# A change to a kernel

A Trainium2 kernel in Tile for eight cores. Each change is traced through the code before it is run; then its result is given, and at the end why.

## The inputs

From the reference program:

~~~python
D_MODEL = 1024
BATCH = 1
SEQ = 512
DEPTH = 2
A_HEADS = 4
A_HEAD_DIM = 256
A_WIDTH = A_HEADS * A_HEAD_DIM
A_CHUNK = 64
CONV_WIDTH = 4
B_GROUPS = 4
B_GROUP_DIM = 256
B_WIDTH = B_GROUPS * B_GROUP_DIM
POOL_WINDOWS = (2, 4, 8, 16)
C_HEADS = 16
C_HEAD_DIM = 64
C_WIDTH = C_HEADS * C_HEAD_DIM
KV_RANK = 256
IDX_HEADS = 4
IDX_DIM = 64
TOP_K_MAX = 256
Q_BLOCK = 128
NUM_BUCKETS = 32
MAX_DISTANCE = 128
EPS = 1e-6
N_EVEN = (DEPTH + 1) // 2
N_ODD = DEPTH // 2
EVEN_SPLITS = (A_WIDTH, A_WIDTH, A_WIDTH, A_WIDTH, A_WIDTH, 2 * A_HEADS, B_WIDTH, B_WIDTH)
EVEN_IN = sum(EVEN_SPLITS)
ODD_SPLITS = (C_WIDTH, KV_RANK, IDX_HEADS * IDX_DIM, IDX_DIM, IDX_HEADS, C_WIDTH)
ODD_IN = sum(ODD_SPLITS)
kernel_name = 'hybrid_mlstm_pool_dsa_gated'
_drawn_inputs = setup_float32
def setup_float32(seed: int = 0) -> dict:
    key = jax.random.key(0)
    ks = jax.random.split(key, 20)
    nrm = jax.random.normal
    f32 = jnp.float32
    b_i = 0.1 * nrm(ks[4], (N_EVEN, A_HEADS), f32)
    b_f = jnp.linspace(3.0, 6.0, A_HEADS, dtype=f32)[None] + 0.1 * nrm(ks[5], (N_EVEN, A_HEADS), f32)
    return {
        'x': nrm(ks[0], (BATCH, SEQ, D_MODEL), f32),
        'e_norm': 1.0 + 0.02 * nrm(ks[1], (N_EVEN, D_MODEL), f32),
        'e_w_in': nrm(ks[2], (N_EVEN, D_MODEL, EVEN_IN), f32) * D_MODEL ** -0.5,
        'e_conv': nrm(ks[3], (N_EVEN, CONV_WIDTH, 2 * A_WIDTH), f32) * CONV_WIDTH ** -0.5,
        'e_b_if': jnp.concatenate([b_i, b_f], axis=-1),
        'e_g_head': 1.0 + 0.02 * nrm(ks[6], (N_EVEN, A_HEADS, A_HEAD_DIM), f32),
        'e_w_pool': nrm(ks[7], (N_EVEN, B_GROUPS, B_GROUP_DIM, B_GROUP_DIM), f32) * B_GROUP_DIM ** -0.5,
        'e_s_pool': 1.0 + 0.02 * nrm(ks[8], (N_EVEN, B_WIDTH), f32),
        'e_w_out': nrm(ks[9], (N_EVEN, A_WIDTH + B_WIDTH, D_MODEL), f32) * (A_WIDTH + B_WIDTH) ** -0.5,
        'o_norm': 1.0 + 0.02 * nrm(ks[10], (N_ODD, D_MODEL), f32),
        'o_w_in': nrm(ks[11], (N_ODD, D_MODEL, ODD_IN), f32) * D_MODEL ** -0.5,
        'o_g_kv': 1.0 + 0.02 * nrm(ks[12], (N_ODD, KV_RANK), f32),
        'o_w_uk': nrm(ks[13], (N_ODD, KV_RANK, C_WIDTH), f32) * KV_RANK ** -0.5,
        'o_w_uv': nrm(ks[14], (N_ODD, KV_RANK, C_WIDTH), f32) * KV_RANK ** -0.5,
        'o_g_q': 1.0 + 0.02 * nrm(ks[15], (N_ODD, C_HEAD_DIM), f32),
        'o_g_k': 1.0 + 0.02 * nrm(ks[16], (N_ODD, C_HEAD_DIM), f32),
        'o_w_out': nrm(ks[17], (N_ODD, C_WIDTH, D_MODEL), f32) * C_WIDTH ** -0.5,
        'rel_bias': 0.5 * nrm(ks[18], (NUM_BUCKETS, C_HEADS), f32),
    }
def setup_float32(seed=0):
    import zlib
    import numpy as np
    out = dict(_drawn_inputs(seed))
    spreads = {}
    factors = {'e_norm': 2.727,
     'e_g_head': 5.667,
     'e_s_pool': 6.663,
     'o_norm': 5.295,
     'o_g_kv': 8.0,
     'o_g_q': 8.0,
     'o_g_k': 8.0}
    for name, (base, spread) in spreads.items():
        noise = np.random.default_rng([zlib.crc32(name.encode()), seed]).standard_normal(out[name].shape)
        drawn = base * np.exp(spread * noise) if base else spread * noise
        out[name] = __import__('jax').numpy.asarray(drawn.astype(out[name].dtype))
    for name, factor in factors.items():
        out[name] = (out[name] * factor).astype(out[name].dtype)
    return out
def setup_inputs():
    return {k: jnp.asarray(v).astype(jnp.bfloat16) for k, v in setup_float32(0).items()}
~~~

## The kernel

This version passes the check below. Parts that the changes do not touch are left out, as marked.

~~~python
import math
from contextlib import ExitStack
import ml_dtypes
import numpy as np
import concourse.bass as bass
from concourse import mybir
from concourse.libnrt import (
    TRN2_NUM_CORES_PER_NODE,
    PhysicalAddress,
    get_dma_mask_from_physical,
    logical_to_physical_core_id,
)
# ... lines 13 to 20 left out
BF = mybir.dt.bfloat16
FH = mybir.dt.float16
# ... lines 23 to 31 left out
def pair_exchange(tc, out, in_):
    with tc.collective(replica_groups=G, shared_outs=[out], sems=2) as cc:
        arrived, passed = cc.sems
        sig = cc.remote_sem_update_broadcast(passed).ins
        for arm in tc.SwitchCoreId([mybir.EngineType.Pool]):
            node = arm.node_id_4 & 1
            me = arm.pa.phys % NODE
# ... lines 39 to 43 left out
            mask = get_dma_mask_from_physical(me, peer)
            assert bin(mask).count("1") == 16
            pa = PhysicalAddress.from_phys(peer)
            cc.remote_dma_fused([
                bass.RemoteDMATransfer(
                    dma_engine_mask=mask,
                    srcs=[in_],
                    dsts=[bass.Dst(out, rid=pa.rid, pnc=pa.pnc, write_sem=arrived.sem)],
                    alu_op=bass.HOSTGEN_ALU_COPY,
# ... lines 53 to 56 left out
def _tables():
# ... lines 58 to 70 left out
    matb = np.ascontiguousarray(np.stack([rev, iia, iib, itop, blk], 1)).astype(bf)
# ... lines 72 to 92 left out
    return ident.astype(bf), matf, matb, onehot.astype(bf), pcore
def kernel(tc, ins, outs):
    nc = tc.nc
    V, A, P, T, SY = nc.vector, nc.scalar, nc.gpsimd, nc.tensor, nc.sync
    ds = bass.ds
# ... lines 98 to 104 left out
    ftab = nc.dram_tensor("ftab", [16, 1024], BF)
    vD = nc.dram_tensor("vD", [512, 1024], FH)
    pid = nc.sync.partition_id()
    ENG = {mybir.EngineType.PE, mybir.EngineType.Activation, mybir.EngineType.DVE}
    with ExitStack() as st:
        st.enter_context(tc.manual_schedule(engines=ENG))
        cp = st.enter_context(tc.sbuf_pool(name="cp", bufs=1))
        wout = cp.tile([128, 16, 1024], BF, name="wout")
        owin = cp.tile([128, 8, 2628], BF, name="owin")
        BT = cp.tile([128, 8, 512], BF, name="BT")
        identb = cp.tile([128, 128], BF, name="identb")
        identh = cp.tile([128, 128], FH, name="identh")
        matb = cp.tile([128, 5, 128], BF, name="matb")
        matf = cp.tile([128, 3, 128], F32, name="matf")
        onesf = cp.tile([128, 128], F32, name="onesf")
        onesb = cp.tile([128, 128], BF, name="onesb")
# ... lines 121 to 125 left out
        xown = cp.tile([128, 1024], BF, name="xown")
        acc = cp.tile([128, 512], F32, name="acc")
        ydA = cp.tile([128, 8, 130], BF, name="ydA")
        ydB = cp.tile([128, 8, 128], BF, name="ydB")
        identf, tri, iif = matf[:, 0, :], matf[:, 1, :], matf[:, 2, :]
        blk = matb[:, 4, :]
        pp = st.enter_context(tc.psum_pool(name="pp", bufs=1))
        turn_ = [0]
# ... lines 134 to 139 stand in the diff
            tj = s0.enter_context(tc.sbuf_pool(name="tj", bufs=2))
            def big():
                return tp.tile([128, 512], F32, tag="big", name="big")
            prow0 = lp.tile([8, 128], BF, name="prow0")
            prow = lp.tile([22, 128], BF, name="prow")
            xs = lp.tile([128, 4, 1024], BF, name="xs")
# ... lines 146 to 153 stand in the diff
            pdst = lp.tile([128, 4, 512], BF, name="pdst")
            usrc = lp.tile([128, 2, 512], BF, name="usrc")
            udst = lp.tile([128, 2, 512], BF, name="udst")
            ysA = lp.tile([128, 8, 130], BF, name="ysA")
            ysB = lp.tile([128, 8, 128], BF, name="ysB")
            warm = psrc[:, 0, :]
            V.memset(psrc[:, 0, :], 0.0)
            x3 = ins["x"][0].rearrange("(j p) d -> p j d", p=128)
            w3 = ins["e_w_in"][0].rearrange("(k p) n -> p k n", p=128)
            wo3 = ins["e_w_out"][0].rearrange("(k p) n -> p k n", p=128)
            ow3 = ins["o_w_in"][0].rearrange("(k p) n -> p k n", p=128)
            def wload(i, base):
                SY.dma_start(out=win[i][:], in_=w3[:, :, ds(base + pid * 128, 128)])
            def after(t, probe):
                P.tensor_copy(out=t, in_=probe)
            SY.dma_start(out=xs[:, 0, :], in_=x3[:, 0, :])
            SY.dma_start(out=identb[:], in_=d_ident[:, :])
# ... lines 171 to 177 stand in the diff
            SY.dma_start(out=prow[4:8, :], in_=ins["e_conv"][0][:, ds(1024 + pid * 128, 128)])
            P.memset(mhalf[:], -0.5)
            P.dma_start(out=bif[:], in_=ins["e_b_if"][0].partition_broadcast(128))
            P.dma_start(out=prow[8:9, :], in_=ins["e_g_head"].rearrange("a h d -> a (h d)"))
            P.dma_start(out=prow[9:10, :], in_=ins["e_s_pool"][:, :])
            P.dma_start(out=prow[10:18, :], in_=ins["o_norm"][0].rearrange("(k p) -> k p", p=128))
            P.dma_start(out=prow[20:22, :], in_=ins["o_g_kv"][0].rearrange("(k p) -> k p", p=128))
            for i in range(2):
                P.dma_start(out=prow[18:19, i * 64:(i + 1) * 64], in_=ins["o_g_q"][:, :])
# ... lines 187 to 199 stand in the diff
            SY.dma_start(out=wp_[:, 0, :], in_=wpl[ds((pid % 2) * 128, 128), :])
            SY.dma_start(out=wp_[:, 1, :], in_=wpl[ds(128 - (pid % 2) * 128, 128), :])
# ... lines 202 to 214 stand in the diff
                junk = tj.tile([128, 1024], BF, tag="junk", name="junk")
                A.activation(junk[:], xs[:, j, :], AF.Square, accum_out=ssx[:, j:j + 1])
            def vsquare(j):
                junk = tj.tile([128, 1024], BF, tag="junk", name="junk")
                V.tensor_tensor_reduce(out=junk[:], in0=xs[:, j, :], in1=xs[:, j, :], op0=ALU.mult, op1=ALU.add,
                                       scale=1.0, scalar=0.0, accum_out=ssx[:, j:j + 1])
# ... lines 221 to 223 left out
            pst = ps([128, 8], BF)
            T.transpose(pst[:], prow0[:], identb[0:8, 0:8])
            V.tensor_copy(out=prm0[:], in_=pst[:])
            def xT(k):
                pt = ps([128, 512], BF)
                for j in range(4):
                    T.transpose(pt[:, j * 128:(j + 1) * 128], xs[:, j, k * 128:(k + 1) * 128], identb[:])
                A.activation(xhi[:, k, :], pt[:], AF.Copy, scale=prm0[:, k:k + 1])
                V.scalar_tensor_tensor(out=xlo[:, k, :], in0=pt[:], scalar=prm0[:, k:k + 1], in1=xhi[:, k, :],
                                       op0=ALU.mult, op1=ALU.subtract)
            def projk(p, i, k):
                T.matmul(p[:], lhsT=win[i][:, k, :], rhs=xhi[:, k, :], start=(k == 0), stop=False)
                T.matmul(p[:], lhsT=win[i][:, k, :], rhs=xlo[:, k, :], start=False, stop=(k == 7))
            def proj(i):
                p = ps([128, 512])
# ... lines 239 to 253 stand in the diff
            gat8 = lp.tile([128, 4, 8], F32, name="gat8")
            gat = lp.tile([128, 4, 2], F32, name="gat")
            half = lp.tile([128, 2], F32, name="half")
# ... lines 257 to 259 left out
            ub = lp.tile([128, 520], F32, name="ub")
            sa = lp.tile([128, 520], F32, name="sa")
            sb = lp.tile([128, 520], F32, name="sb")
# ... lines 263 to 268 stand in the diff
            for k in range(4):
                xT(k)
                if k == 2:
# ... lines 272 to 297 stand in the diff
            V.tensor_reduce(out=gat[:], in_=gat8[:].rearrange("p j (a h) -> p j a h", a=2), axis=AX.X, op=ALU.add)
            fg = gat[:, :, 1]
            A.activation(ab[:], fg, AF.Abs)
            A.activation(ab[:], ab[:], AF.Exp, scale=-1.0)
            A.activation(ab[:], ab[:], AF.Ln, bias=1.0)
            def evac(p, cb, i):
                V.tensor_tensor(out=cb[:, 8:520], in0=p[:], in1=rsB[:], op=ALU.mult)
                c = big()
                A.activation(c[:], cb[:, 8:520], AF.Copy, scale=prm[:, 4 * i + 3:4 * i + 4])
# ... lines 307 to 310 left out
            def tanh(c):
                th = big()
                A.activation(th[:], c[:], AF.Tanh, scale=0.5)
                return th
            def silu_mul(c, th):
                s2 = big()
                V.scalar_tensor_tensor(out=s2[:], in0=th[:], scalar=1.0, in1=c[:], op0=ALU.add, op1=ALU.mult)
                return s2
            def silu_hi(s2, i):
                A.activation(psrc[:, 2 * i, :], s2[:], AF.Copy, scale=(1.0 if i == 0 else 1.0 / 64))
            def silu_lo(s2, i):
                V.scalar_tensor_tensor(out=psrc[:, 2 * i + 1, :], in0=s2[:], scalar=(1.0 if i == 0 else 1.0 / 64),
                                       in1=psrc[:, 2 * i, :], op0=ALU.mult, op1=ALU.subtract)
            cq = evac(pq, cbq, 0)
            A.preload_act_table_set("exp_and_others")
            V.scalar_tensor_tensor(out=lf[:], in0=fg, scalar=0.0, in1=ab[:], op0=ALU.min, op1=ALU.subtract)
            V.tensor_copy(out=pre[:, 1:2], in_=lf[:, 0:1])
            V.tensor_tensor(out=pre[:, 2:3], in0=lf[:, 0:1], in1=lf[:, 1:2], op=ALU.add)
            V.tensor_tensor(out=pre[:, 3:4], in0=pre[:, 2:3], in1=lf[:, 2:3], op=ALU.add)
            pk_ = ps([128, 512])
            for k in range(3):
                projk(pk_, 1, k)
            pB = ps([128, 4])
            T.matmul(pB[:], lhsT=tri, rhs=lf[:], start=True, stop=False)
            T.matmul(pB[:], lhsT=onesf[:], rhs=pre[:], start=False, stop=True)
# ... lines 336 to 349 stand in the diff
            for j in range(3):
                tap(ck, cbk, 1, j)
            tk = tanh(ck)
            silu_lo(s2q, 0)
            MB = lp.tile([128, 512], F32, name="MB")
            V.tensor_tensor_scan(out=MB[:], data0=pa[:], data1=mhalf[:, 0:1].to_broadcast([128, 512]), initial=0.0, op0=ALU.max, op1=ALU.max)
# ... lines 356 to 400 stand in the diff
            for gi, sh in enumerate((2, 4, 8)):
                V.scalar_tensor_tensor(out=nxt[:, 8:520], in0=cur[:, 8 - sh:520 - sh], scalar=pcore[:, gi:gi + 1],
                                       in1=cur[:, 8:520], op0=ALU.mult, op1=ALU.add)
                cur, nxt = nxt, cur
            pl_ = big()
            V.scalar_tensor_tensor(out=pl_[:], in0=cur[:, 8:520], scalar=pcore[:, 5:6], in1=ub[:, 8:520],
                                   op0=ALU.mult, op1=ALU.subtract)
            V.tensor_tensor(out=cur[:, 8:24], in0=cur[:, 8:24], in1=pcore[:, 6:22], op=ALU.mult)
            V.tensor_tensor(out=pl_[:, 0:16], in0=cur[:, 8:24], in1=ub[:, 8:24], op=ALU.subtract)
            A.copy(out=usrc[:, 0, :], in_=pl_[:])
            V.tensor_tensor(out=usrc[:, 1, :], in0=pl_[:], in1=usrc[:, 0, :], op=ALU.subtract)
            pair_exchange(tc, udst[:], usrc[:])
            after(wout[0:1, 0, 0:1], udst[0:1, 0, 0:1])
            SY.dma_start(out=wout[:, 0:8, :], in_=wo3[:, 0:8, :])
            V.tensor_tensor(out=mcol[:], in0=pM[:], in1=bcol[:], op=ALU.add)
            A.activation(em[:], mcol[:], AF.Exp, scale=-2.0)
            def gate(p, name):
                z = big()
                V.tensor_tensor(out=z[:], in0=p[:], in1=rsB[:], op=ALU.mult)
                th = big()
                A.activation(th[:], z[:], AF.Tanh, scale=0.5)
# ... lines 422 to 425 left out
            for j in range(4):
                w = 512 - 128 * j
                t0 = 128 * j
                p = ps([128, w])
                n = 0
                for src in (psrc, pdst):
                    for (ki, qi) in ((2, 0), (2, 1), (3, 0)):
                        T.matmul(p[:], lhsT=src[:, ki, t0:t0 + 128], rhs=src[:, qi, t0:512], start=(n == 0),
                                 stop=(n == 5))
                        n += 1
                wf = big()
                V.tensor_tensor(out=wf[:, 0:w], in0=p[:], in1=DT[j][:], op=ALU.mult)
                wh = lp.tile([128, w], BF, name="wh%d" % j)
                wl = lp.tile([128, w], BF, name="wl%d" % j)
                A.copy(out=wh[:], in_=wf[:, 0:w])
# ... lines 441 to 447 stand in the diff
            V.tensor_tensor(out=osc[:], in0=po[:], in1=rsB[:], op=ALU.mult)
            tho = lp.tile([128, 512], F32, name="tho")
            A.activation(tho[:], osc[:], AF.Tanh, scale=0.5)
            pY = ps([128, 512])
            n = 0
            for i, src in enumerate((usrc, udst)):
                for b in range(2):
                    T.matmul(pY[:], lhsT=wp_[:, i, :], rhs=src[:, b, :], start=(n == 0), stop=(n == 3))
                    n += 1
            yb = big()
            V.scalar_tensor_tensor(out=yb[:], in0=pY[:], scalar=half[:, 1:2], in1=szb[:], op0=ALU.mult, op1=ALU.mult)
            def put(y, dst):
                yv = y[:].rearrange("p (s f) -> p s f", s=8)
                A.copy(out=dst[:, :, 0:64], in_=yv)
                V.tensor_tensor(out=dst[:, :, 64:128], in0=yv, in1=dst[:, :, 0:64], op=ALU.subtract)
            put(yb, ysB)
            tile_mesh_alltoall_device(tc, ydB[:], ysB[:], replica_groups=G)
            after(owin[0:1, 0, 0:1], ydB[0:1, 0, 0:1])
            SY.dma_start(out=owin[:, :, 0:1024], in_=ow3[:, :, 0:1024])
            pza = proj(5)
            pQ = ps([128, 4])
            for i in range(4):
                for j in range(i + 1):
                    for wi_, ww in enumerate((WH, WL)):
                        T.matmul(pQ[:, i:i + 1], lhsT=ww[j][:, (i - j) * 128:(i - j + 1) * 128], rhs=onesb[:, 0:1],
                                 start=(j == 0 and wi_ == 0), stop=(j == i and wi_ == 1))
            pN = ps([128, 512])
            n = 0
            for j in range(4):
                for (vv, ww) in ((vhi, WH), (vlo, WH), (vhi, WL)):
# ... lines 478 to 484 left out
            sq = big()
            A.activation(sq[:], ho[:], AF.Square)
# ... lines 487 to 492 stand in the diff
            V.scalar_tensor_tensor(out=ysA[:, :, 128:130].bitcast(F32).rearrange("p (j a) o -> p j (a o)", a=2),
# ... lines 494 to 512 stand in the diff
            P.tensor_tensor(out=ctile[:], in0=ctile[:], in1=io[:], op=ALU.add)
        with ExitStack() as s1:
            lp = s1.enter_context(tc.sbuf_pool(name="mp", bufs=1))
            tp = s1.enter_context(tc.sbuf_pool(name="mt", bufs=2))
# ... lines 517 to 526 stand in the diff
            P.memset(qbd[:], 0.0)
            g2 = lp.tile([128, 1], F32, name="g2")
            P.tensor_tensor(out=g2[:], in0=prm[:, 18:19], in1=prm[:, 19:20], op=ALU.mult)
            P.tensor_scalar(out=g2[:], in0=g2[:], scalar1=0.125, scalar2=None, op0=ALU.mult)
            xf = lp.tile([128, 4, 2, 64], F32, name="xf")
            xn = lp.tile([128, 4, 2, 128], BF, name="xn")
            xnh = lp.tile([128, 4, 2, 64], FH, name="xnh")
            ss1 = lp.tile([128, 1], F32, name="ss1")
            rs1 = lp.tile([128, 1], F32, name="rs1")
            with ExitStack() as s2:
                pst = ps([128, 8])
                T.matmul(pst[:], lhsT=pcore[:, 30:158], rhs=ydA[:, :, 128:130].bitcast(F32).rearrange("p r o -> p (r o)"),
# ... lines 539 to 541 left out
                P.tensor_tensor(out=hsc[:], in0=hsc[:], in1=mhalf[:], op=ALU.pow)
                for h in range(4):
                    p = ps([128, 512])
                    for n in range(2):
                        for i in range(4):
                            r, b = 2 * h + i // 2, i % 2
                            T.matmul(p[n * 64:(n + 1) * 64, :], lhsT=ydA[:, r, b * 64:(b + 1) * 64],
# ... lines 549 to 554 stand in the diff
                for kk in range(4):
                    T.transpose(pts[kk // 2][:, kk % 2, :, :].rearrange("p a f -> p (a f)"),
                                acc[:, kk * 128:(kk + 1) * 128], identf)
                pss = ps([128, 1])
                T.matmul(pss[:], lhsT=iif, rhs=ss1[:], start=True, stop=True)
                for m in range(2):
                    sl = slice(2 * m, 2 * m + 2)
                    V.tensor_tensor(out=xf[:, sl, :, :], in0=pts[m][:],
                                    in1=prm[:, 10:18].rearrange("p (n k) -> p k n", n=2)[:, sl, :].unsqueeze(3).to_broadcast([128, 2, 2, 64]),
                                    op=ALU.mult)
                    A.copy(out=xn[:, sl, :, 0:64], in_=xf[:, sl, :, :])
                A.preload_act_table_set("natural_log_exp_and_others")
                V.tensor_scalar(out=rs1[:], in0=pss[:], scalar1=1.0 / 1024, scalar2=EPS, op0=ALU.mult, op1=ALU.add)
                P.tensor_tensor(out=rs1[:], in0=rs1[:], in1=mhalf[:, 0:1], op=ALU.pow)
# ... lines 569 to 574 stand in the diff
                             start=(k == 0), stop=(k == 7))
                pQI = ps([128, 256])
                def qi_k(k):
                    T.matmul(pQI[:], lhsT=xn[:, k // 2, k % 2, :], rhs=owin[:, (k % 2) * 4 + k // 2, 1280:1536],
# ... lines 579 to 582 left out
                V.tensor_scalar(out=kir[:], in0=pKI[:, 0:64].unsqueeze(1).to_broadcast([128, 2, 64]), scalar1=rs1[:],
                                scalar2=None, op0=ALU.mult)
                wir = lp.tile([128, 4], F32, name="wir")
                A.copy(out=wir[:], in_=pKI[:, 64:68])
                pk = ps([128, 64])
# ... lines 588 to 591 left out
                A.copy(out=qir[:], in_=pQI[:].rearrange("p (h f) -> p h f", h=4).unsqueeze(2).to_broadcast([128, 4, 2, 64]))
                kis_s = lp.tile([128, 128], BF, name="kis_s")
                V.tensor_copy(out=kis_s[:, 0:64], in_=pk[:])
# ... lines 595 to 602 stand in the diff
                             start=True, stop=True)
                pW = ps([128, 4])
                T.matmul(pW[:], lhsT=iif, rhs=wir[:], start=True, stop=True)
                qiT = lp.tile([128, 4, 64], BF, name="qiT")
                V.tensor_copy(out=qiT[:], in_=pq[:])
# ... lines 608 to 620 stand in the diff
                        for k in range(8):
                            T.matmul(p[:, i, :], lhsT=owin[:, k, base + i * 128:base + (i + 1) * 128], rhs=xnh[:, k % 4, k // 4, :],
                                     start=(k == 0), stop=(k == 7))
                    return p
                def rnorm(p, ones, m, width, name):
                    sq_ = tp.tile([128, m, 64], BF, tag="sq%d" % m, name="sq")
                    A.activation(sq_[:], p[:], AF.Square)
                    s = ps([128, 512 if m == 8 else 64])
# ... lines 629 to 632 left out
                            T.matmul(s[:], lhsT=ones, rhs=sq_[:, i, :], start=(i == 0), stop=(i == m - 1))
                    r = lp.tile([128, 512 if m == 8 else 64], F32, name=name)
# ... lines 635 to 641 stand in the diff
                    for hf in range(2):
                        for l in range(2):
                            T.matmul(p[hf * 64:(hf + 1) * 64, :], lhsT=qiT[:, h, :],
                                     rhs=kiG[:, hf * 4:hf * 4 + 4, l * 64:(l + 1) * 64], start=(l == 0), stop=(l == 1))
                    r = tp.tile([128, 256], F32, tag="ri", name="ri")
# ... lines 647 to 652 stand in the diff
                for i in range(2):
                    A.activation(ckf[:, i, :], pC[:, i, :], AF.Copy, scale=prm[:, 20 + i:21 + i])
                P.tensor_tensor(out=ckT[:], in0=ckf[:], in1=rc[:].unsqueeze(1).to_broadcast([128, 2, 64]), op=ALU.mult)
                pK = ps([128, 8, 64])
                for m in range(8):
                    for i in range(2):
                        T.matmul(pK[:, m, :], lhsT=wuk[:, i, m * 128:(m + 1) * 128], rhs=ckT[:, i, :], start=(i == 0),
                                 stop=(i == 1))
                kf = lp.tile([128, 8, 64], F32, name="kf")
                A.copy(out=kf[:], in_=pK[:])
                rk = rnorm(pK, blk, 8, 64, "rk")
                vsend = lp.tile([64, 1024], FH, name="vsend")
                for n in range(2):
                    p = ps([64, 512])
# ... lines 667 to 669 left out
                    A.copy(out=vsend[:, n * 512:(n + 1) * 512], in_=p[:])
                ksend = lp.tile([128, 512], FH, name="ksend")
                P.tensor_tensor(out=ksend[:], in0=kf[:].rearrange("p a f -> p (a f)"), in1=rk[:], op=ALU.mult)
                kG = lp.tile([128, 8, 512], FH, name="kG")
                with tc.collective(replica_groups=G, shared_outs=[kG[:], vD[:, :]], sems=2) as cc:
                    i2 = cc.remote_dma_broadcast_einops(vD[:, :], vsend[:], remote_sem=cc.sems[1], repeat="R p f -> S (R p) f")
                    i1 = cc.remote_dma_broadcast_einops(kG[:], ksend[:], remote_sem=cc.sems[0], repeat="R p f -> S p R f")
                    cc.wait_inc(cc.sems[1], i2, acquire=[vD[:, :]])
# ... lines 678 to 683 stand in the diff
                rq = rnorm(pQ, blk, 8, 64, "rq")
                rq3 = rq[:].rearrange("p (a f) -> p a f", a=8)
                for a in range(2):
                    h_ = slice(a * 64, a * 64 + 64)
                    P.tensor_tensor(out=qbd[h_, :, a * 64:a * 64 + 64], in0=qf[h_, :, :], in1=rq3[h_, :, :], op=ALU.mult)
                pZ = colproj(1604, 8)
                zt = lp.tile([128, 8, 64], F32, name="zt")
                zs = lp.tile([128, 8, 64], F32, name="zs")
                A.activation(zs[:], pZ[:], AF.Copy, scale=0.5)
                A.activation(zt[:], pZ[:], AF.Tanh, scale=0.5)
                szT = lp.tile([128, 8, 64], F32, name="szT")
                P.tensor_tensor(out=szT[:], in0=zt[:], in1=zs[:], op=ALU.mult)
                P.tensor_tensor(out=szT[:], in0=szT[:], in1=zs[:], op=ALU.add)
# ... lines 697 to 713 left out
                mb = lp.tile([128, 256], BF, name="mb")
                V.tensor_scalar(out=mb[:], in0=sc[:], scalar1=th[:], scalar2=-1e30, op0=ALU.is_lt, op1=ALU.mult)
# ... lines 716 to 725 stand in the diff
                T.matmul(LT[i][:, 0:256], lhsT=matb[:, 1, :], rhs=mb[:], start=False, stop=False)
                T.matmul(LT[i][:, 256:512], lhsT=matb[:, 2, :], rhs=mb[:], start=False, stop=True)
            NM, SM, PT, ST, PO = {}, {}, {}, {}, {}
            def rmax(i):
                NM[i] = tp.tile([128, 1], F32, tag="nm", bufs=4, name="nm")
                V.tensor_reduce(out=NM[i][:], in_=LT[i][:], axis=AX.X, op=ALU.max, negate=True)
            def expo(i):
                PE_[i] = tp.tile([128, 512], FH, tag="pe", bufs=3, name="pe")
                SM[i] = tp.tile([128, 1], F32, tag="sm", bufs=4, name="sm")
                A.activation(PE_[i][:], LT[i][:], AF.Exp, bias=NM[i][:], accum_out=SM[i][:])
            def diag(i):
                V.reciprocal(out=SM[i][:], in_=SM[i][:])
                DG[i] = tp.tile([128, 128], FH, tag="dg", bufs=3, name="dg")
                V.tensor_scalar(out=DG[i][:], in0=identh[:], scalar1=SM[i][:], scalar2=None, op0=ALU.mult)
            def turn(i):
                PT[i] = bank(5 + i % 2, [128, 4, 128])
                for j in range(4):
                    T.matmul(PT[i][:, j, :], lhsT=PE_[i][:, j * 128:(j + 1) * 128], rhs=DG[i][:], start=True, stop=True)
            def copy(i):
                ST[i] = tp.tile([128, 4, 128], FH, tag="sT", name="sT")
                A.copy(out=ST[i][:], in_=PT[i][:])
            def values(i):
                PO[i] = bank(7, [128, 128])
# ... lines 749 to 751 left out
            def gated(i):
                for a in range(2):
                    h_ = slice(a * 64, a * 64 + 64)
# ... lines 755 to 766 stand in the diff
            rmax(1)
            diag(0)
            for s in range(10):
# ... lines 770 to 773 left out
                if s < 8:
                    turn(s)
# ... lines 776 to 794 stand in the diff
                for n in range(2):
                    cc.wait_inc(cc.sems[n], inc[n], acquire=[fG[n][hs[n]]])
            for n in range(2):
                (SY if n else A).dma_start(
                    out=out[0].rearrange("(r t) d -> t r d", r=8)[:, :, n * 512:(n + 1) * 512],
                    in_=fG[n][hs[n]])
~~~

## The check

Each version is built for the chip and then run in the instruction-level simulator with its race detector on. The run must end, and the outputs must be finite and agree with the reference within bounds. A version can fail by a data race, a semaphore race, a deadlock, NaN or inf, wrong values, a read of memory that it has not written, or a refusal by the build. The simulator fills memory that was never written with NaN and refuses most reads of bytes that still belong to an earlier tile. Tile gives a tile its slot at its first write; tiles of one tag take their slots in the order in which the code first writes them, while other ready work may be reordered; a deadlock over slots is found when the kernel is built.

## Change 1, to the kernel above

~~~diff
--- before.py
+++ after.py
@@ -134,6 +134,10 @@
         def ps(shape, dt=F32):
             turn_[0] += 1
             return pp.tile(shape, dt, tag="b%d" % (turn_[0] % 8), name="ps")
+        def keep_warm(n, src):
+            p = ps([128, 512])
+            for _ in range(n):
+                T.matmul(p[:], lhsT=src[:, 0:128], rhs=src, start=True, stop=True)
         with ExitStack() as s0:
             lp = s0.enter_context(tc.sbuf_pool(name="lp", bufs=1))
             tp = s0.enter_context(tc.sbuf_pool(name="tp", bufs=6))
@@ -146,8 +150,7 @@
             xhi = lp.tile([128, 8, 512], BF, name="xhi")
             xlo = lp.tile([128, 8, 512], BF, name="xlo")
             win = [lp.tile([128, 8, 128], BF, name="win%d" % i) for i in range(6)]
-            wv = lp.tile([128, 8, 128], BF, name="wv")
-            wg = lp.tile([128, 8, 8], BF, name="wg")
+            wv = lp.tile([128, 8, 136], BF, name="wv")
             wp_ = lp.tile([128, 2, 128], BF, name="wp_")
             bif = lp.tile([128, 8], BF, name="bif")
             psrc = lp.tile([128, 4, 512], BF, name="psrc")
@@ -171,7 +174,8 @@
             for j in range(1, 4):
                 SY.dma_start(out=xs[:, j, :], in_=x3[:, j, :])
             SY.dma_start(out=prow0[:], in_=ins["e_norm"][0].rearrange("(k p) -> k p", p=128))
-            SY.dma_start(out=wg[:], in_=w3[:, :, 5120:5128])
+            SY.dma_start(out=wv[:, :, 128:136], in_=w3[:, :, 5120:5128])
+            SY.dma_start(out=wv[:, :, 0:128], in_=w3[:, :, ds(2048 + pid * 128, 128)])
             wload(0, 0)
             SY.dma_start(out=matf[:], in_=d_matf[:, :, :])
             SY.dma_start(out=prow[0:4, :], in_=ins["e_conv"][0][:, ds(pid * 128, 128)])
@@ -187,13 +191,12 @@
                 P.dma_start(out=prow[19:20, i * 64:(i + 1) * 64], in_=ins["o_g_k"][:, :])
             SY.dma_start(out=pcore[:], in_=d_pcore[ds(pid, 1), :, :].rearrange("a p f -> (a p) f"))
             wload(1, 1024)
-            SY.dma_start(out=wv[:], in_=w3[:, :, ds(2048 + pid * 128, 128)])
             wload(2, 5128)
+            wload(3, 6152)
             oh = lp.tile([32, 1024], BF, name="oh")
             rb = lp.tile([32, 16], BF, name="rb")
             SY.dma_start(out=oh[:], in_=d_onehot[:, :])
             SY.dma_start(out=rb[:], in_=ins["rel_bias"][:, :])
-            wload(3, 6152)
             SY.dma_start(out=matb[:], in_=d_matb[:, :, :])
             wload(4, 3072)
             wpl = ins["e_w_pool"][0].rearrange("g c d -> (g c) d")
@@ -202,13 +205,12 @@
             wload(5, 4096)
             SY.dma_start(out=xown[0:64, :], in_=ins["x"][0][ds(pid * 64, 64), :])
             SY.dma_start(out=wout[:, 8:16, :], in_=wo3[:, 8:16, :])
+            SY.dma_start(out=owin[:, :, 1024:1604], in_=ow3[:, :, 1024:1604])
             V.memset(onesf[:], 1.0)
             V.memset(onesb[:], 1.0)
             P.memset(xown[64:128, :], 0.0)
             A.preload_act_table_set("natural_log_exp_and_others")
-            pwarm = ps([128, 512])
-            for i in range(10):
-                T.matmul(pwarm[:], lhsT=warm[:, 0:128], rhs=warm, start=True, stop=True)
+            keep_warm(10, warm)
             ssx = lp.tile([128, 4], F32, name="ssx")
             rst = lp.tile([128, 4], F32, name="rst")
             def square(j):
@@ -239,15 +241,16 @@
                 for k in range(8):
                     projk(p, i, k)
                 return p
-            def bcast_diag(col):
-                dg = big()
-                P.tensor_tensor(out=dg[:].rearrange("p (j f) -> p j f", j=4),
-                                in0=identf.unsqueeze(1).to_broadcast([128, 4, 128]),
-                                in1=col.unsqueeze(2).to_broadcast([128, 4, 128]), op=ALU.mult)
-                return dg
-            def bcast_mm(dg):
+            def diag_of(eng, col, row):
+                dg = row.rearrange("p (j f) -> p j f", j=4)
+                eng.tensor_tensor(out=dg, in0=identb[:].unsqueeze(1).to_broadcast([128, 4, 128]),
+                                  in1=col.unsqueeze(2).to_broadcast([128, 4, 128]), op=ALU.mult)
+                return row
+            def bcast_mm(dgs):
                 pb = ps([128, 512])
-                T.matmul(pb[:], lhsT=onesf[:], rhs=dg[:], start=True, stop=True)
+                for i, dg in enumerate(dgs):
+                    T.matmul(pb[:], lhsT=onesb[:], rhs=dg, start=(i == 0),
+                             stop=(i == len(dgs) - 1))
                 return pb
             vhi = lp.tile([128, 4, 128], BF, name="vhi")
             vlo = lp.tile([128, 4, 128], BF, name="vlo")
@@ -263,6 +266,9 @@
             c4 = lambda n: lp.tile([128, 4], F32, name=n)
             ab, lf, pre, bcol, acol, mcol, em, den = (
                 c4(n) for n in ("ab", "lf", "pre", "bcol", "acol", "mcol", "em", "den"))
+            rsh = lp.tile([128, 4], BF, name="rsh")
+            rsl = lp.tile([128, 4], BF, name="rsl")
+            ach = lp.tile([128, 4], BF, name="ach")
             P.memset(pre[:, 0:1], 0.0)
             for b in (cbq, cbk, ub, sa, sb):
                 P.memset(b[:, 0:8], 0.0)
@@ -272,26 +278,30 @@
                     square(3)
                     P.tensor_scalar(out=ssx[:], in0=ssx[:], scalar1=1.0 / 1024, scalar2=EPS, op0=ALU.mult, op1=ALU.add)
                     P.tensor_tensor(out=rst[:], in0=ssx[:], in1=mhalf[:], op=ALU.pow)
-                    dg = bcast_diag(rst[:])
-            pg = ps([128, 4, 8])
+                    P.tensor_copy(out=rsh[:], in_=rst[:])
+                    P.tensor_tensor(out=rsl[:], in0=rst[:], in1=rsh[:], op=ALU.subtract)
+                    dgs = [diag_of(P, rsh[:], usrc[:, 0, :]), diag_of(P, rsl[:], usrc[:, 1, :])]
+            pv = [ps([128, 2, 136]) for _ in range(2)]
             pq = ps([128, 512])
             for k in range(8):
                 if k + 4 < 8:
                     xT(k + 4)
                 for j in range(4):
-                    T.matmul(pg[:, j, :], lhsT=xhi[:, k, j * 128:(j + 1) * 128], rhs=wg[:, k, :],
-                             start=(k == 0 and j == 0), stop=False)
-                    T.matmul(pg[:, j, :], lhsT=xlo[:, k, j * 128:(j + 1) * 128], rhs=wg[:, k, :],
-                             start=False, stop=(k == 7 and j == 3))
+                    T.matmul(pv[j // 2][:, j % 2, :], lhsT=xhi[:, k, j * 128:(j + 1) * 128], rhs=wv[:, k, :],
+                             start=(k == 0 and j % 2 == 0), stop=False)
+                    T.matmul(pv[j // 2][:, j % 2, :], lhsT=xlo[:, k, j * 128:(j + 1) * 128], rhs=wv[:, k, :],
+                             start=False, stop=(k == 7 and j % 2 == 1))
                 projk(pq, 0, k)
                 if k == 5:
                     pst = ps([128, 22], BF)
                     T.transpose(pst[:], prow[:, :], identb[0:22, 0:22])
                     A.copy(out=prm[:], in_=pst[:])
                 if k == 6:
-                    prb = bcast_mm(dg)
+                    prb = bcast_mm(dgs)
                     A.copy(out=rsB[:], in_=prb[:])
-            V.tensor_tensor(out=gat8[:], in0=pg[:], in1=rst[:].unsqueeze(2).to_broadcast([128, 4, 8]), op=ALU.mult)
+            for jj in range(2):
+                V.tensor_tensor(out=gat8[:, 2 * jj:2 * jj + 2, :], in0=pv[jj][:, :, 128:136],
+                                in1=rst[:, 2 * jj:2 * jj + 2].unsqueeze(2).to_broadcast([128, 2, 8]), op=ALU.mult)
             V.tensor_tensor(out=gat8[:], in0=gat8[:], in1=bif[:].unsqueeze(1).to_broadcast([128, 4, 8]), op=ALU.add)
             V.tensor_tensor(out=gat8[:], in0=gat8[:], in1=pcore[:, 22:30].unsqueeze(1).to_broadcast([128, 4, 8]),
                             op=ALU.mult)
@@ -336,14 +346,15 @@
             tap(cq, cbq, 0, 0)
             V.tensor_copy(out=bcol[:], in_=pB[:])
             V.tensor_tensor(out=acol[:], in0=gat[:, :, 0], in1=bcol[:], op=ALU.subtract)
-            dga = bcast_diag(acol[:])
+            V.tensor_copy(out=ach[:], in_=acol[:])
+            dga = diag_of(V, ach[:], psrc[:, 3, :])
             tap(cq, cbq, 0, 1)
             tap(cq, cbq, 0, 2)
             tq = tanh(cq)
             for k in range(3, 8):
                 projk(pk_, 1, k)
             V.tensor_scalar(out=half[:], in0=prm[:, 8:10], scalar1=0.5, scalar2=None, op0=ALU.mult)
-            pa = bcast_mm(dga)
+            pa = bcast_mm([dga])
             ck = evac(pk_, cbk, 1)
             s2q = silu_mul(cq, tq)
             silu_hi(s2q, 0)
@@ -356,45 +367,28 @@
             s2k = silu_mul(ck, tk)
             silu_hi(s2k, 1)
             silu_lo(s2k, 1)
-            pv = ps([128, 4, 128])
-            for k in range(8):
-                for j in range(4):
-                    T.matmul(pv[:, j, :], lhsT=xhi[:, k, j * 128:(j + 1) * 128], rhs=wv[:, k, :],
-                             start=(k == 0 and j == 0), stop=False)
-                    T.matmul(pv[:, j, :], lhsT=xlo[:, k, j * 128:(j + 1) * 128], rhs=wv[:, k, :],
-                             start=False, stop=(k == 7 and j == 3))
             DT = [lp.tile([128, 512 - 128 * j], F32, name="DT%d" % j) for j in range(4)]
             dd = big()[:].rearrange("p (j f) -> p j f", j=4)
             for j in range(4):
                 P.tensor_scalar(out=dd[:, j, :], in0=MB[:, j * 128:(j + 1) * 128], scalar1=acol[:, j:j + 1],
-                                scalar2=0.0, op0=ALU.subtract, op1=ALU.max)
+                                scalar2=-80.0, op0=ALU.subtract, op1=ALU.max)
             P.affine_select(out=dd, in_=dd, pattern=[[0, 4], [1, 128]], compare_op=ALU.is_ge, fill=1e4, base=0,
                             channel_multiplier=-1)
             for j in range(3):
                 A.activation(DT[j][:, 128:], MB[:, (j + 1) * 128:512], AF.Exp, scale=-1.0, bias=acol[:, j:j + 1])
             for j in range(4):
-                A.activation(vhi[:, j, :], pv[:, j, :], AF.Copy, scale=rst[:, j:j + 1])
+                A.activation(vhi[:, j, :], pv[j // 2][:, j % 2, 0:128], AF.Copy, scale=rst[:, j:j + 1])
             for j in range(4):
-                V.scalar_tensor_tensor(out=vlo[:, j, :], in0=pv[:, j, :], scalar=rst[:, j:j + 1],
+                V.scalar_tensor_tensor(out=vlo[:, j, :], in0=pv[j // 2][:, j % 2, 0:128], scalar=rst[:, j:j + 1],
                                        in1=vhi[:, j, :], op0=ALU.mult, op1=ALU.subtract)
             for j in range(4):
                 A.activation(DT[j][:, 0:128], dd[:, j, :], AF.Exp, scale=-1.0)
             pair_exchange(tc, pdst[:], psrc[:])
             pu = proj(2)
-            fsb = lp.tile([16, 1024], BF, name="fsb")
-            for n in range(2):
-                pf = ps([16, 512])
-                T.matmul(pf[:], lhsT=rb[:], rhs=oh[:, n * 512:(n + 1) * 512], start=True, stop=True)
-                A.copy(out=fsb[:, n * 512:(n + 1) * 512], in_=pf[:])
-            P.dma_start(out=ftab[:, :], in_=fsb[:])
             pM = ps([128, 4])
             for j in range(4):
                 T.matmul(pM[:, j:j + 1], lhsT=MB[:, j * 128:(j + 1) * 128], rhs=identf[:, 0:1], start=True, stop=True)
-            after(owin[0:1, 0, 1024:1025], pdst[0:1, 0, 0:1])
-            SY.dma_start(out=owin[:, :, 1024:1604], in_=ow3[:, :, 1024:1604])
-            for hh in range(2):
-                src = bass.AP(ftab, hh * 1024 + 448 - 64 * pid, [[1, 64], [2048, 8], [1, 512]])
-                SY.dma_start(out=BT[hh * 64:(hh + 1) * 64, :, :], in_=src)
+            pzb = proj(3)
             V.tensor_tensor(out=ub[:, 8:520], in0=pu[:], in1=rsB[:], op=ALU.mult)
             V.tensor_tensor(out=sa[:, 8:520], in0=ub[:, 8:520], in1=ub[:, 7:519], op=ALU.add)
             cur, nxt = sa, sb
@@ -441,7 +435,6 @@
                 V.tensor_tensor(out=wl[:], in0=wf[:, 0:w], in1=wh[:], op=ALU.subtract)
                 WH.append(wh)
                 WL.append(wl)
-            pzb = proj(3)
             szb = gate(pzb, "szb")
             po = proj(4)
             osc = big()
@@ -487,6 +480,23 @@
             ya = big()
             V.scalar_tensor_tensor(out=ya[:], in0=ho[:], scalar=half[:, 0:1], in1=sza[:], op0=ALU.mult, op1=ALU.mult)
             put(ya, ysA)
+            fsb = lp.tile([16, 1024], BF, name="fsb")
+            for n in range(2):
+                pf = ps([16, 512])
+                T.matmul(pf[:], lhsT=rb[:], rhs=oh[:, n * 512:(n + 1) * 512], start=True, stop=True)
+                A.copy(out=fsb[:, n * 512:(n + 1) * 512], in_=pf[:])
+            pb = ps([128, 512])
+            for n in range(2):
+                hs = slice(n * 64, (n + 1) * 64)
+                cs = slice(n * 512, (n + 1) * 512)
+                T.matmul(pb[hs, :], lhsT=matb[:, 3, 0:64], rhs=xown[:, cs], start=True, stop=False)
+            def outb(rs):
+                for r in rs:
+                    for b in range(2):
+                        for n in range(2):
+                            T.matmul(pb[n * 64:(n + 1) * 64, :], lhsT=ydB[:, r, b * 64:(b + 1) * 64],
+                                     rhs=wout[:, 8 + r, n * 512:(n + 1) * 512], start=False, stop=(r == 7 and b == 1))
+            outb(range(3))
             pR = ps([128, 4])
             for j in range(4):
                 T.matmul(pR[:, j:j + 1], lhsT=sq[:, j * 128:(j + 1) * 128], rhs=onesf[:, 0:1], start=True, stop=True)
@@ -494,19 +504,12 @@
                                    in0=den[:].unsqueeze(2).to_broadcast([128, 4, 2]), scalar=4 * EPS * 128,
                                    in1=pR[:].unsqueeze(2).to_broadcast([128, 4, 2]), op0=ALU.mult, op1=ALU.add)
             tile_mesh_alltoall_device(tc, ydA[:].bitcast(mybir.dt.uint16), ysA[:].bitcast(mybir.dt.uint16), replica_groups=G)
-            pb = ps([128, 512])
-            for n in range(2):
-                hs = slice(n * 64, (n + 1) * 64)
-                cs = slice(n * 512, (n + 1) * 512)
-                T.matmul(pb[hs, :], lhsT=matb[:, 3, 0:64], rhs=xown[:, cs], start=True, stop=False)
-            for r in range(8):
-                for b in range(2):
-                    for n in range(2):
-                        T.matmul(pb[n * 64:(n + 1) * 64, :], lhsT=ydB[:, r, b * 64:(b + 1) * 64],
-                                 rhs=wout[:, 8 + r, n * 512:(n + 1) * 512], start=False, stop=(r == 7 and b == 1))
+            outb(range(3, 8))
+            P.dma_start(out=ftab[:, :], in_=fsb[:])
             A.copy(out=acc[:], in_=pb[:])
             P.tensor_copy(out=identh[:], in_=identb[:])
             io = lp.tile([128, 256], F32, name="io")
+            after(io[0:1, 0:1], ydB[0:1, 0, 0:1])
             P.iota(io[:], pattern=[[1, 256]], base=0, channel_multiplier=0, allow_small_or_imprecise_dtypes=True)
             P.tensor_scalar(out=ctile[:], in0=io[:], scalar1=pcore[:, 3:4], scalar2=-1e30, op0=ALU.is_gt, op1=ALU.mult)
             P.tensor_scalar(out=io[:], in0=io[:], scalar1=-1e-30, scalar2=pcore[:, 4:5], op0=ALU.mult, op1=ALU.add)
@@ -517,10 +520,12 @@
             wuk = lp.tile([128, 2, 1024], BF, name="wuk")
             wuv = lp.tile([128, 2, 1024], BF, name="wuv")
             wo = lp.tile([128, 8, 1024], BF, name="wo")
-            after(owin[0:1, 0, 1604:1605], ydA[0:1, 0, 0:1])
+            after(wuk[0:1, 0, 0:1], ydA[0:1, 0, 0:1])
             SY.dma_start(out=wuk[:], in_=ins["o_w_uk"][0].rearrange("(k p) n -> p k n", p=128))
             SY.dma_start(out=wuv[:], in_=ins["o_w_uv"][0].rearrange("(k p) n -> p k n", p=128))
-            SY.dma_start(out=owin[:, :, 1604:2628], in_=ow3[:, :, 1604:2628])
+            for hh in range(2):
+                src = bass.AP(ftab, hh * 1024 + 448 - 64 * pid, [[1, 64], [2048, 8], [1, 512]])
+                SY.dma_start(out=BT[hh * 64:(hh + 1) * 64, :, :], in_=src)
             epsc = lp.tile([128, 1], F32, name="epsc")
             V.memset(epsc[:], EPS)
             qbd = lp.tile([128, 8, 128], FH, name="qbd")
@@ -549,6 +554,7 @@
                                      rhs=wout[:, r, n * 512:(n + 1) * 512], start=(i == 0), stop=(i == 3))
                     V.scalar_tensor_tensor(out=acc[:], in0=p[:], scalar=hsc[:, h:h + 1], in1=acc[:],
                                            op0=ALU.mult, op1=ALU.add)
+                keep_warm(2, wout[:, 0, 0:512])
                 junk = tp.tile([128, 512], F32, tag="junk", name="junk")
                 A.activation(junk[:], acc[:], AF.Square, accum_out=ss1[:])
                 pts = [ps([128, 2, 2, 64]) for _ in range(2)]
@@ -569,6 +575,7 @@
                 for m in range(2):
                     sl = slice(2 * m, 2 * m + 2)
                     V.tensor_tensor(out=xn[:, sl, :, 64:128], in0=xf[:, sl, :, :], in1=xn[:, sl, :, 0:64], op=ALU.subtract)
+                keep_warm(4, wout[:, 0, 0:512])
                 pKI = ps([128, 68])
                 for k in range(8):
                     T.matmul(pKI[:], lhsT=xn[:, k // 2, k % 2, :], rhs=owin[:, (k % 2) * 4 + k // 2, 1536:1604],
@@ -595,8 +602,8 @@
                 V.tensor_tensor(out=kis_s[:, 64:128], in0=pk[:], in1=kis_s[:, 0:64], op=ALU.subtract)
                 kiG = lp.tile([128, 8, 128], BF, name="kiG")
                 tile_mesh_allgather_device(tc, kiG[:], kis_s[:], "R p f -> S p R f", replica_groups=G)
-                after(wo[0:1, 0, 0:1], kiG[0:1, 0, 0:1])
-                SY.dma_start(out=wo[:], in_=ins["o_w_out"][0].rearrange("(k p) n -> p k n", p=128))
+                after(owin[0:1, 0, 1604:1605], kiG[0:1, 0, 0:1])
+                SY.dma_start(out=owin[:, :, 1604:2628], in_=ow3[:, :, 1604:2628])
                 pq = ps([128, 4, 64])
                 for h in range(4):
                     T.matmul(pq[:, h, :], lhsT=qir[:, h, :, :].rearrange("p a f -> p (a f)"), rhs=iif[:, 0:64],
@@ -608,13 +615,6 @@
                 V.tensor_tensor(out=qiT[64:128, :, :], in0=pq[64:128, :, :], in1=qiT[64:128, :, :], op=ALU.subtract)
                 wid = lp.tile([128, 4], F32, name="wid")
                 V.tensor_copy(out=wid[:], in_=pW[:])
-                dgr = lp.tile([64, 64], F32, name="dgr")
-                V.tensor_scalar(out=dgr[:], in0=identf[0:64, 0:64], scalar1=rs1[0:64, :], scalar2=None, op0=ALU.mult)
-                pR = ps([128, 64])
-                T.matmul(pR[:], lhsT=onesf[0:64, :], rhs=dgr[:], start=True, stop=True)
-                for n in range(2):
-                    V.tensor_tensor(out=xnh[:, :, n, :], in0=xf[:, :, n, :],
-                                    in1=pR[:].unsqueeze(1).to_broadcast([128, 4, 64]), op=ALU.mult)
                 def colproj(base, m):
                     p = ps([128, m, 64])
                     for i in range(m):
@@ -635,7 +635,7 @@
                     A.activation(r[:], s[:], AF.Ln, scale=1.0 / width, bias=epsc[:])
                     A.activation(r[:], r[:], AF.Exp, scale=-0.5)
                     return r
-                pC = colproj(1024, 2)
+                keep_warm(4, wout[:, 0, 0:512])
                 sc = lp.tile([128, 256], F32, name="sc")
                 for h in range(4):
                     p = ps([128, 256])
@@ -647,6 +647,14 @@
                     A.activation(r[:], p[:], AF.Relu)
                     V.scalar_tensor_tensor(out=sc[:], in0=r[:], scalar=wid[:, h:h + 1],
                                            in1=(ctile[:] if h == 0 else sc[:]), op0=ALU.mult, op1=ALU.add)
+                dgr = lp.tile([64, 64], F32, name="dgr")
+                V.tensor_scalar(out=dgr[:], in0=identf[0:64, 0:64], scalar1=rs1[0:64, :], scalar2=None, op0=ALU.mult)
+                pR = ps([128, 64])
+                T.matmul(pR[:], lhsT=onesf[0:64, :], rhs=dgr[:], start=True, stop=True)
+                for n in range(2):
+                    V.tensor_tensor(out=xnh[:, :, n, :], in0=xf[:, :, n, :],
+                                    in1=pR[:].unsqueeze(1).to_broadcast([128, 4, 64]), op=ALU.mult)
+                pC = colproj(1024, 2)
                 rc = rnorm(pC, onesb[:], 2, 256, "rc")
                 ckT = lp.tile([128, 2, 64], FH, name="ckT")
                 ckf = lp.tile([128, 2, 64], F32, name="ckf")
@@ -678,6 +686,8 @@
                     cc.wait_inc(cc.sems[0], i1, acquire=[kG[:]])
                 vS = lp.tile([128, 4, 1024], FH, name="vS")
                 SY.dma_start(out=vS[:], in_=vD[:, :].rearrange("(j p) f -> p j f", p=128))
+                after(wo[0:1, 0, 0:1], kG[0:1, 0, 0:1])
+                SY.dma_start(out=wo[:], in_=ins["o_w_out"][0].rearrange("(k p) n -> p k n", p=128))
                 pQ = colproj(0, 8)
                 qf = lp.tile([128, 8, 64], F32, name="qf")
                 A.activation(qf[:], pQ[:], AF.Copy, scale=g2[:])
@@ -716,10 +726,10 @@
             base = turn_[0] + 1
             bank = lambda i, shape: pp.tile(shape, F32, tag="b%d" % ((base + i) % 8), name="pa")
             oz = lp.tile([128, 8, 64], BF, name="oz")
-            pF = bank(0, [128, 512])
+            pF = [bank(0, [128, 512]), bank(4, [128, 512])]
             LT, PE_, DG = {}, {}, {}
             def logits(i):
-                LT[i] = bank(1 + i % 4, [128, 512])
+                LT[i] = bank(1 + i % 3, [128, 512])
                 T.matmul(LT[i][:], lhsT=qbd[:, i, :], rhs=kG[:, :, i * 64:(i + 1) * 64], start=True, stop=False)
                 T.matmul(LT[i][:], lhsT=matb[:, 0, :], rhs=BT[:, i, :], start=False, stop=False)
             def mask(i):
@@ -755,12 +765,15 @@
                     V.tensor_tensor(out=oz[h_, i, :], in0=PO[i][h_, h_], in1=szT[h_, i, :], op=ALU.mult)
             def project(i):
                 for n in range(2):
-                    T.matmul(pF[n * 64:(n + 1) * 64, :], lhsT=oz[:, i, :], rhs=wo[:, i, n * 512:(n + 1) * 512],
+                    T.matmul(pF[n][n * 64:(n + 1) * 64, :], lhsT=oz[:, i, :], rhs=wo[:, i, n * 512:(n + 1) * 512],
                              start=False, stop=(i == 7))
-            T.matmul(pF[:], lhsT=identf, rhs=acc[:], start=True, stop=False)
-            for i in range(4):
+            for n in range(2):
+                T.matmul(pF[n][n * 64:(n + 1) * 64, :], lhsT=identf[:, n * 64:(n + 1) * 64], rhs=acc[:], start=True, stop=False)
+            for i in range(3):
                 logits(i)
-            for i in range(4):
+            for i in range(8):
+                T.matmul(bank(5, [128, 512])[:], lhsT=identb[:], rhs=wout[:, 0, 0:512], start=True, stop=True)
+            for i in range(3):
                 mask(i)
             rmax(0)
             expo(0)
@@ -776,19 +789,19 @@
                     copy(s)
                 if s + 1 < 8:
                     diag(s + 1)
+                if s + 3 < 8:
+                    logits(s + 3)
+                    mask(s + 3)
                 if 1 <= s < 9:
                     values(s - 1)
                     gated(s - 1)
                 if 2 <= s:
                     project(s - 2)
-                if s + 4 < 8:
-                    logits(s + 4)
-                    mask(s + 4)
             fin = [lp.tile([128, 512], BF, name="fin%d" % n) for n in range(2)]
             fG = [lp.tile([128, 8, 512], BF, name="fG%d" % n) for n in range(2)]
             hs = [slice(n * 64, (n + 1) * 64) for n in range(2)]
-            A.copy(out=fin[0][hs[0], :], in_=pF[hs[0], :])
-            V.tensor_copy(out=fin[1][hs[1], :], in_=pF[hs[1], :])
+            A.copy(out=fin[0][hs[0], :], in_=pF[0][hs[0], :])
+            V.tensor_copy(out=fin[1][hs[1], :], in_=pF[1][hs[1], :])
             with tc.collective(replica_groups=G, shared_outs=[fG[0][hs[0]], fG[1][hs[1]]], sems=2) as cc:
                 inc = [cc.remote_dma_broadcast_einops(fG[n][hs[n]], fin[n][hs[n]], remote_sem=cc.sems[n],
                                                       repeat="R p f -> S p R f") for n in range(2)]
~~~

### Trace

1. Hunks in order.
 - `keep_warm` added: one `ps` tile, n matmuls, no reader.
 - `wg` removed; `wv` widened to [128,8,136].
 - Gate columns load into `wv[:, :, 128:136]`, value columns into `wv[:, :, 0:128]`.
 - `wload(3)` is issued earlier; `owin[:, :, 1024:1604]` is loaded early.
 - The warm-up uses `keep_warm(10, warm)`.
 - `bcast_diag` becomes `diag_of` with bf16 rows; `bcast_mm` takes a list and `onesb`.
 - New `rsh`, `rsl`, `ach`.
 - The main loop: `pg` [128,4,8] is replaced by two tiles `pv` [128,2,136]; `dgs` live in `usrc`; `gat8` is read from `pv`.
 - `dga` in `psrc[:, 3, :]`.
 - The later `pv` block is removed; clamp -80; `vhi`/`vlo` read the early `pv`; the `fsb`, `ftab`, `BT` work moves; `pzb = proj(3)` moves up.
 - `outb` is split into r 0..2 and 3..7; `after(io...)` added.
 - `after(wuk...)`, `BT` load, `owin` 1604: and `wo` loads move.
 - Further `keep_warm` calls; `dgr`/`pR`/`xnh`/`pC` move behind the scores.
 - Tail: `pF` on two banks, logits on three banks, warm matmuls on bank 5.

2. Weights. Are bytes 0:136 of `wv` written before the loop reads them? Two `SY.dma_start` lines write 128:136 and 0:128 of the same tile name, and the matmuls read `wv[:, k, :]` afterwards. Both precede the readers in program order, so Tile makes the reads wait. `wg` has no remaining printed reader. Closed.

3. Bank fit of `pv`. Each tile is 2 × 136 × 4 = 1088 bytes, under the 2 KiB bank. `start` is set for j even at k = 0, and j odd at k = 0 writes other columns with start False. The Trainium skill's PSUM page says a first matmul clears the written-bits of the whole bank, so j odd overwrites its clear columns. `stop` falls on j odd at k = 7. The accumulation itself is sound.

4. Diagonals in borrowed rows. `diag_of(P, rsh[:], usrc[:, 0, :])` writes [128,512] bf16 viewed as [128,4,128]; the row is only rewritten by `A.copy(out=usrc[:, 0, :], in_=pl_[:])`, after `bcast_mm(dgs)`. `psrc[:, 3, :]` is read by `bcast_mm([dga])` and rewritten later by `silu_lo(s2k, 1)`. GpSimd touches only SBUF here. Tile orders these tracked accesses. Closed.

5. Rounded `ach`. Does a bf16 running maximum break the decay? `MB` feeds `DT`, `pM`, `mcol` and `em` alike, so the stabiliser is shifted consistently; `MB - acol` can now be slightly negative, which the -80 clamp allows. The affine select then fills the non-causal places with 1e4, giving exp(-1e4) = 0. Nothing overflows.

6. PSUM slots in the main loop. The rule is `turn_[0] += 1` and `tag="b%d" % (turn_[0] % 8)` in pool `pp` with `bufs=1`: eight tags with one slot each, so a tile meets its tag again eight `ps` calls later. Does `pv` outlive eight calls? Let n be the counter at the first `pv`.
 - `pv = [ps([128, 2, 136]) for _ in range(2)]`: n and n+1.
 - `pq = ps([128, 512])`: n+2.
 - Trip k = 0: `xT(4)` calls `pt = ps([128, 512], BF)`: n+3.
 - k = 1, 2, 3: `xT(5)`, `xT(6)`, `xT(7)`: n+4, n+5, n+6.
 - k = 4: no call, as k + 4 = 8.
 - k = 5: `pst = ps([128, 22], BF)`: n+7.
 - k = 6: `prb = bcast_mm(dgs)`, whose `pb = ps([128, 512])` is n+8.
 n+8 has the tag of n, so `prb` asks for the one slot of `pv[0]`.

7. Is `pv[0]` finished at k = 6? No. On trip k = 7 the matmuls still write `pv[j // 2]` for j = 0, 1, with stop at `k == 7 and j % 2 == 1`. After the loop `gat8` reads `pv[jj][:, :, 128:136]`, and far below `vhi` and `vlo` read `pv[j // 2][:, j % 2, 0:128]`. The slot is released only after all those accesses.

8. Can another order save it? `ENG` puts PE, Activation and DVE under `tc.manual_schedule`, so the tensor queue keeps written order. The matmul of `prb` at k = 6 stands ahead of the k = 7 matmuls on that engine. It waits for the release of `pv[0]`, which waits for those later matmuls and for reads that depend on them. This is a closed cycle. Even a free order within the loop would not help: `rsB` comes from `prb`, `evac(pq, cbq, 0)` needs `rsB`, and through `ck`, `silu_lo(s2k, 1)` and the DVE order it stands before the `vlo` reads.

9. Cross-check with the old numbering, to be sure the count has the right base. There `pg` = n, `pq` = n+1, the four `pt` = n+2..n+5, `pst` = n+6, `prb` = n+7: distinct tags. `pk_` = n+8 then reused `pg`'s slot after the `gat8` read, and `pB` = n+9 reused `pq`'s after `evac`. The extra tile shifts everything by one. The loop lines are all printed, so no unseen `ps` call lies between n and n+8; the base n drops out modulo 8.

10. A second meeting of the same kind. After the loop `pk_` = n+9 takes the tag of `pv[1]` = n+1, with its first matmuls before the `vhi`/`vlo` reads that hold `pv[1]`. `pk_` feeds `ck` by `evac(pk_, cbk, 1)`, which is ahead of those reads in the Activation and DVE order. That is another cycle.

11. Other places. `outb(range(3))` accumulates into `pb` with the start matmul on each partition half first, and `ydB` is an earlier exchange's output. `fsb` reaches `ftab` through `P.dma_start` before the `BT` loads, and Tile tracks that DRAM tensor. In the tail, `LT` uses banks 1 to 3; `logits(s + 3)` comes after `expo(s)` would have read the earlier tile, which the omitted lines 770 to 773 govern. `pF` occupies banks 0 and 4, bank 5 serves the unread warm tiles and then `PT`, 6 `PT`, 7 `PO`: no clash of tags there.

12. Weighing. The slot cycle of steps 6 to 8 depends on no timing: every schedule must give `prb` the slot of a tile with later users. It is met at build time, when slots are assigned, before any number is computed. The forecast is a deadlock over the PSUM slot shared by `pv[0]` and `prb`.

Verdict before the run: it deadlocks (chance of passing: 4 in 100).

### Result

The version deadlocked.

~~~text
concourse.bass_interp.DeadlockException: Deadlock detected!
Tile ps_384 (needed by I-385, InstMatmult from kernel.py::252) is waiting for a slot of tag 'b7' of pool 'pp' (bufs=1); all of that tag's slots are held by ps_280.
If the tiles on a line above must be live at the same time, raise bufs= for their tag or give some of them another tag.
Core 0, ins I-386, InstMatmult from kernel.py::252 deadlocked waiting for instruction I-385, InstMatmult from kernel.py::252 to start in instruction I-386
Core 0, ins I-387, InstTensorCopy from kernel.py::301 deadlocked waiting for instruction I-386, InstMatmult from kernel.py::252 to complete in instruction I-387
Core 0, ins I-388, InstMatmult from kernel.py::290 deadlocked waiting for instruction I-386, InstMatmult from kernel.py::252 to start in instruction I-388
Core 0, ins I-389, InstMatmult from kernel.py::292 deadlocked waiting for instruction I-388, InstMatmult from kernel.py::290 to start in instruction I-389
Core 0, ins I-390, InstMatmult from kernel.py::290 deadlocked waiting for instruction I-389, InstMatmult from kernel.py::292 to start in instruction I-390
Core 0, ins I-391, InstMatmult from kernel.py::292 deadlocked waiting for instruction I-390, InstMatmult from kernel.py::290 to start in instruction I-391
Core 0, ins I-391, InstMatmult from kernel.py::292 deadlocked waiting for instruction I-389, InstMatmult from kernel.py::292 to start in instruction I-391
Core 0, ins I-392, InstMatmult from kernel.py::290 deadlocked waiting for instruction I-391, InstMatmult from kernel.py::292 to start in instruction I-392
Core 0, ins I-394, InstMatmult from kernel.py::290 deadlocked waiting for instruction I-393, InstMatmult from kernels/tile
~~~

## Trying a fix

Steps 6 to 8 found it: ps_384 is prb (n+8), ps_280 is pv[0] (n), tag b7. Step 10's pk_ against pv[1] is the same slip. Advancing the counter by three before prb passes both pv tiles and live pq, curing both.

~~~diff
--- before.py
+++ after.py
@@ -298,4 +298,5 @@
                     A.copy(out=prm[:], in_=pst[:])
                 if k == 6:
+                    turn_[0] += 3
                     prb = bcast_mm(dgs)
                     A.copy(out=rsB[:], in_=prb[:])
~~~

prb becomes n+11, sharing with the finished pt of xT(4); pk_, pB and pa take n+12 to n+14, also finished pt slots, and pu takes that of pst. pM and pzb at n+16 and n+17 reuse the pv slots after the vhi and vlo reads, which need no later tensor work. Later spacing is unchanged and no space is added. The moved exchanges and the left-out tail lines could still hide a second fault. Chance of passing: 83 in 100.

The patched version passed the check.

The pass confirms that the three-step skip removes the build deadlock and that the work moved around the exchanges and the tail, left-out lines included, hide no second failure in this check; the patched version was not run on a chip. The try speaks of moved exchanges, but the exchange calls in the diff are unchanged lines: what moves is the loads, the `after` probes and the tensor work around them. The patch cures the fault and keeps every part of the change. In exchange, `pM` and `pzb` must wait for the `vhi` and `vlo` reads. The `pk_` half of the cure was never run alone.

## Why change 1 failed

The rule is in `ps`: `turn_[0] += 1` with `tag="b%d" % (turn_[0] % 8)` in a pool of `bufs=1` gives eight single slots, so the eighth call after a tile needs that tile's slot. Before the change the loop had one long-lived gate tile, `pg`, which left `prb` at n+7 on a tag of its own, and the value tile was made only after the loop.

On a chip. The build stops while the instructions are being ordered, so no program exists and nothing reaches a chip.

The trace in hindsight. Steps 6 to 8 decided it: the count from n to n+8, then the later users of `pv[0]` behind `prb` on the tensor queue; both hold when recounted. Step 10's second cycle follows from the printed order, but the build stopped at the first and no run shows the second alone; the patched version lacks it, since `pk_` is n+12 there. Step 11's remark on the `LT` banks rests on left-out lines, and the build failure did not test it; the patched version, whose tail is the same, passed.

To carry over. When a change adds a tile to a rotating set of one-slot PSUM tags, recount the allocations from each long-lived tile to the next use of its tag, and check that none of its remaining reads or writes has to wait, through an engine's fixed order or through data, for the first write of the tile that takes its slot.
